# A change to a kernel

A Trainium2 kernel in raw Bass. Each change is traced through the code before it is run; then its result is given, and at the end why.

## The inputs

From the reference program:

~~~python
D_MODEL = 1024
BATCH = 1
SEQ = 256
DEPTH = 2
N_MIXERS = 3
D_FF = 2816
N_SUB = 3
EPS = 1e-6
A_HEADS = 8
A_DK = D_MODEL // A_HEADS
A_DV = D_MODEL // A_HEADS
A_CHUNK = 64
B_HEADS = 8
B_DH = D_MODEL // (2 * B_HEADS)
B_ROT = B_DH // 4
ROPE_THETA = 500000.0
Q_BLOCK = 128
C_WIDTH = 3
N_A = (DEPTH + 2) // N_MIXERS
N_B = (DEPTH + 1) // N_MIXERS
N_C = DEPTH // N_MIXERS
HEAD_DIM = 64
NSA_HEADS = 8
NSA_KV_GROUPS = 2
NSA_HPG = NSA_HEADS // NSA_KV_GROUPS
NSA_WIDTH = NSA_HEADS * HEAD_DIM
KV_WIDTH = NSA_KV_GROUPS * HEAD_DIM
CMP_BLOCK = 32
CMP_STRIDE = 16
CMP_HIDDEN = 128
SEL_BLOCK = 64
SEL_TOPK = 16
WINDOW = 512
GM_GROUPS = 8
GM_CHUNK = 128
GM_WIDTH = GM_GROUPS * HEAD_DIM
N_BRANCH = 2
ROPE_THETA_2 = 10000.0
NEG = -1e30
FORCE = 1e4
IN_SIZES = [NSA_WIDTH, 6 * KV_WIDTH, 3 * NSA_HEADS, 2 * GM_WIDTH, D_MODEL, D_MODEL]
IN_WIDTH = sum(IN_SIZES)
IN_SPLITS = np.cumsum(IN_SIZES)[:-1].tolist()
_drawn_inputs = setup_inputs
def setup_inputs(seed=0):
    out = dict(first_inputs(seed))
    for name, value in second_inputs(seed + 1).items():
        if name != "x":
            out[name + "_2"] = value
    return out
def setup_inputs(seed=0):
    import zlib
    import numpy as np
    out = dict(_drawn_inputs(seed))
    spreads = {}
    factors = {'a_onorm': 4.339,
     'b_qk_g': 5.111,
     'b_subln': 54.256,
     'cmp_pe_2': 52.242,
     'gm_ln_g_2': 61.268,
     'gm_ln_b_2': 69.567,
     'gm_bs_2': 46.308,
     'cmp_w1_2': 3.975,
     'cmp_w2_2': 3.597,
     'ffn_w_in_2': 3.253,
     'ffn_w_out_2': 3.278}
    for name, (base, spread) in spreads.items():
        noise = np.random.default_rng([zlib.crc32(name.encode()), seed]).standard_normal(out[name].shape)
        drawn = base * np.exp(spread * noise) if base else spread * noise
        out[name] = __import__('jax').numpy.asarray(drawn.astype(out[name].dtype))
    for name, factor in factors.items():
        out[name] = (out[name] * factor).astype(out[name].dtype)
    return out
~~~

## The kernel

This version passes the check below. Parts that the changes do not touch are left out, as marked.

~~~python
import math
from contextlib import ExitStack
import concourse.bass as bass
from concourse import mybir
F32 = mybir.dt.float32
F32R = mybir.dt.float32r
I32 = mybir.dt.int32
ACT = mybir.ActivationFunctionType
ALU = mybir.AluOpType
AX = mybir.AxisListType.X
P = 128
S = 256
NT = S // P
D = 1024
ND = D // P
F = 2816
CF = 256
NF = F // CF
PIECE = 2048
RING = 3
# ... lines 21 to 23 left out
MODS = 9 * ND
# ... lines 25 to 32 left out
C_ID = 0
# ... lines 34 to 49 left out
def whole(order, width=512):
# ... lines 51 to 55 left out
PIECES_C = (whole((512, 0)) + whole((1024,), 280) + whole((1816, 1304, 2328, 2840, 3352, 3864))
            + [(k0, C_IN + h * 512, 512) for h in range(2) for k0 in (0, 4)]
            + [(k0, C_OUT + h * 512, 512) for k0 in (0, 4) for h in range(2)])
class Tally:
    def __init__(self, **credits):
        self.n, self.i, self.per = dict(credits), None, {}
    def next(self, sem, by=1):
        name = label(sem)
        self.n[name] = self.n.get(name, 0) + by
        per = self.per.get(name, 0) if self.i is not None else 0
        return self.i * per + self.n[name] if per else self.n[name]
    def enter(self, i, per):
        self.i, self.per, self.before = i, {label(s): k for s, k in per}, dict(self.n)
    def leave(self, turns):
        for name in self.n:
            before, per = self.before.get(name, 0), self.per.get(name, 0)
            assert self.n[name] - before == per, (name, self.n[name] - before, per)
            self.n[name] = before + turns * per
        self.i, self.per = None, {}
def label(sem):
    return sem if isinstance(sem, str) else sem.name
def bc(ap, shape):
    return ap.broadcast_to(shape)
def build(nc, T, out, upto=99):
    with ExitStack() as ctx:
        def sb(name, shape, dt=F32):
            return ctx.enter_context(nc.sbuf_tensor(name, shape, dt))
        def sem(name):
            return ctx.enter_context(nc.semaphore(name))
        PY = ctx.enter_context(nc.psum_tensor("PY", [P, 4, 512], F32))
        GU = ctx.enter_context(nc.psum_tensor("GU", [P, 2, 512], F32))
        TM = ctx.enter_context(nc.psum_tensor("TM", [P, 2, 512], F32))
# ... lines 88 to 94 left out
        xH = sb("xH", [P, ND, S], F32R)
        xL = sb("xL", [P, ND, S], F32R)
# ... lines 97 to 101 left out
        gB = sb("gB", [P, D])
        cst = sb("cst", [P, C_END])
        M = sb("M", [P, ARENA])
        w2_ = sb("w2_", [P, 2, 64])
# ... lines 106 to 108 left out
        mod = sb("mod", [P, 4 * MODS])
# ... lines 110 to 115 left out
        turns_i = sb("turns_i", [P, NT, 8], I32)
        turns_f = sb("turns_f", [P, NT, 8])
        ang = sb("ang", [P, 2, NT, 8])
        wrap = sb("wrap", [P, 2, NT, 8])
        lam = sb("lam", [P, 8])
        ones = sb("ones", [P, 1])
# ... lines 122 to 128 stand in the diff
        diag = M[:, 2 * D:2 * D + NT * P].rearrange("p (t s) -> p t s", t=NT)
        start_ = [M[:, ARENA - (n + 1) * PIECE:ARENA - n * PIECE] for n in range(START_RING)]
        PT = PY[:, :, :].rearrange("p (t b) (d s) -> p t (b d) s", t=NT, s=P)
        xH2 = xH[:, :, :].rearrange("p (b d) s -> p b (d s)", d=2)
        xL2 = xL[:, :, :].rearrange("p (b d) s -> p b (d s)", d=2)
        ident = cst[:, C_ID:C_ID + P]
# ... lines 135 to 155 left out
        gates = M[:, 2720:2768].rearrange("p (t h c b) -> p t h c b", t=NT, h=4, c=2)
# ... lines 157 to 160 left out
        w1_ = [M[:, 5120:7168], M[:, 8192:10240]]
# ... lines 162 to 167 left out
        ws_ = M[:, 10240:11264].rearrange("p (g s) -> p g s", s=P)
        wsT = M[:, 11264:12288]
        yT = wsT
        ln_ = M[:, 12288:13312].rearrange("p (a n) -> p a n", a=2)
# ... lines 172 to 190 left out
        TMf = TM[:, :, :].rearrange("p b n -> p (b n)")
# ... lines 192 to 207 left out
        s_x = sem("s_x")
# ... lines 209 to 214 left out
        s_y = sem("s_y")
        s_xn = sem("s_xn")
        s_xt = sem("s_xt")
        s_modf0 = sem("s_modf0")
        s_modf1 = sem("s_modf1")
        s_xh = sem("s_xh")
# ... lines 221 to 226 stand in the diff
        s_h = sem("s_h")
        s_ht = sem("s_ht")
        s_hh = sem("s_hh")
        s_hl = sem("s_hl")
        s_out = sem("s_out")
        s_readA = sem("s_readA")
# ... lines 233 to 245 left out
        s_w1 = sem("s_w1")
        s_gm = sem("s_gm")
# ... lines 248 to 284 left out
        def _(sp):
            t = Tally()
            def load(src, words=PIECE):
                slot = t.next("piece") % RING
                sp.wait_ge(s_split, t.next(s_split))
                for g in range(2):
                    half = slice(g * words // 2, (g + 1) * words // 2)
                    sp.dma_start(raw[:, slot, half], src[:, half]).then_inc(s_raw[slot], 16)
            def load_up(l, j, c, q):
# ... lines 294 to 320 stand in the diff
                    load_ada(MIXER_CHUNKS[1], 0)
                    load_ada(MIXER_CHUNKS[1], 1)
            def load_start(c, q):
                n = t.next("start")
                slot = n % START_RING
                if n > START_RING:
                    sp.wait_ge(s_startfree, n - START_RING)
                sp.dma_start(start_[slot], T["ada_t"][2 * c + q]).then_inc(s_start[slot], 16)
            def load_cond(k):
                sp.dma_start(cond[:, :], T["cond"][k:k + 1, :].broadcast_to([P, D])).then_inc(s_cond, 16)
            def load_ada(c, q):
                v = T["ada_t"].rearrange("(c q) p n -> q p c n", q=2)
                slot = t.next("ada") % ADA_RING
                sp.wait_ge(s_adafree, t.next(s_adafree))
                sp.dma_start(ada[:, slot, :], v[q, :, bass.ds(c, 1), :].rearrange("p c n -> p (c n)")
                             ).then_inc(s_ada[slot], 16)
            def late_constants():
                sp.dma_start(cst[:, P:C_END], T["table"][:, P:C_END]).then_inc(s_late, 16)
                sp.dma_start(posi[:, :], T["positions"][0].rearrange("(t p) -> p t", p=P),
                             allow_slow_non_contiguous=True).then_inc(s_late, 16)
                for to, name in ((vb[:, :], "a_onorm"), (vb2[:, 0:P], "b_qk_g"), (vb2[:, P:2 * P], "b_subln"),
                                 (vb2[:, 2 * P:4 * P], "b_lam")):
                    n = to.shape[1]
                    sp.dma_start(to, T[name].rearrange(
                        "a n -> (a n)" if len(T[name].shape) == 2 else "a b n -> (a b n)").unsqueeze(0).broadcast_to(
                        [P, n])).then_inc(s_late, 16)
            def ffn(l, j):
                load_up(l, j, 0, 0)
                load_up(l, j, 0, 1)
                if (l, j) == (1, 2):
# ... lines 351 to 378 stand in the diff
            for c in range(ADA_FIRST):
                for q in range(2):
                    load_start(c, q)
                if c == 1:
                    sp.dma_start(x[:, :, :], T["x"][0].rearrange("(t p) d -> p t d", p=P)).then_inc(s_in, 16)
            for l, j in PHASES:
                if j != 1:
                    ffn(l, j)
# ... lines 387 to 401 stand in the diff
                             .rearrange("p (a n) -> p a n", a=2)).then_inc(s_late, 16)
            for i in range(NT):
                if len(PHASES) == 12:
                    sp.wait_ge(s_final, i + 1)
                else:
                    sp.wait_ge(s_x, NT * len(PHASES))
                sp.dma_start(out[0, i * P:(i + 1) * P, :], x[:, i, :]).then_inc(s_out, 16)
            sp.wait_ge(s_out, 16 * NT)
        @block.scalar
        def _(act):
            t = Tally(done=RING)
            def cut(words=PIECE, early=0):
                slot, to = t.next("piece") % RING, t.next("weights") % RING
                act.wait_ge(s_raw[slot], t.next(s_raw[slot], 32))
                act.wait_ge(s_eaten, t.next(s_eaten) - early)
                act.activation(wH[:, to, 0:words], raw[:, slot, 0:words], ACT.Copy).then_inc(s_high, 1)
            def cut_last():
# ... lines 419 to 421 left out
                act.activation(lastH[:, :], raw[:, slot, :], ACT.Copy).then_inc(s_high, 1)
            def root_table():
                act.activation(st[:, 7:8], ones[:, :], ACT.Sqrt)
            def squares(i, first=False):
                if first and i == 0:
                    act.wait_ge(s_in, 16)
                for h in range(2):
                    half = slice(h * 512, (h + 1) * 512)
                    if not first:
                        s = s_x if h else s_xs
# ... lines 432 to 438 left out
            def norm(l, j, before):
                m = (3 * l + j) * 3 * ND
# ... lines 441 to 443 left out
                for i in range(NT):
# ... lines 445 to 450 left out
                    def high(b):
                        act.activation(xH[:, 2 * b:2 * b + 2, toks], modf[:, i, 2 * b:2 * b + 2, :],
                                       ACT.Copy).then_inc(s_xh, 1)
                    def modulate(b):
                        for d in (2 * b, 2 * b + 1):
                            ins = act.activation(modf[:, i, d, :], PT[:, i, d, :], ACT.Identity,
                                                 bias=mod[:, m + d:m + d + 1], scale=scl[:, d:d + 1])
# ... lines 458 to 470 left out
            def silu_gate():
                act.wait_ge(s_eaten, t.next("done", 2))
                act.activation(sh[:, 0, :, :], GU[:, :, 0:CF], ACT.Silu).then_inc(s_silu, 1)
# ... lines 474 to 476 left out
            def hidden_high():
                act.wait_ge(s_ht, t.next(s_ht))
                act.activation(hH[:, :, :].rearrange("p f s -> p (f s)"), TM[:, 0, :], ACT.Copy).then_inc(s_hh, 1)
            def silu_tile(i):
                if i == 0:
                    act.wait_ge(s_up, t.next(s_up))
                else:
                    act.wait_ge(s_eaten, t.next("done", 2))
                act.activation(sh[:, 0, i, :], GU[:, i, 0:CF], ACT.Silu).then_inc(s_silu, 1)
            def high_tile(i):
                act.wait_ge(s_ht, t.next(s_ht))
                toks = slice(i * P, (i + 1) * P)
                act.activation(hHt[:, :, :] if i else hH[:, :, toks],
                               TM[:, 0, :].rearrange("p (f s) -> p f s", f=2)[:, :, toks], ACT.Copy).then_inc(s_hh, 1)
            def ffn(l, j, before):
# ... lines 492 to 496 left out
                def loop(count):
                    with act.Fori(0, count) as i:
                        t.enter(i, [("piece", 3), ("weights", 3), (s_eaten, 3), ("done", 3), (s_ht, 1)]
                                + [(s, 32) for s in s_raw])
                        cut()
                        hidden_high()
                        cut()
                        cut()
# ... lines 505 to 511 stand in the diff
                hidden_high()
                if (l, j) != PHASES[-1]:
                    cut(early=1)
                silu_tile(0)
                high_tile(0)
# ... lines 517 to 519 left out
                t.next("done", 2)
# ... lines 521 to 526 left out
            def evacuate(dst, src, func=ACT.Copy):
                act.wait_ge(s_eaten, t.next("done", 2))
# ... lines 529 to 532 left out
            def high_out(dst, src):
                act.wait_ge(s_ot, t.next(s_ot))
                act.activation(dst, src, ACT.Copy).then_inc(s_xh, 1)
            def hgrn():
# ... lines 537 to 541 left out
                for grp in range(2):
                    forget, query = (GUf, PAf) if grp else (PAf, GUf)
                    act.wait_ge(s_eaten, t.next("done", 2))
# ... lines 545 to 548 left out
                    act.wait_ge(s_eaten, t.next("done", 2))
# ... lines 550 to 575 left out
                t.next("done", 4)
            def high_bank(b):
                act.wait_ge(s_ot, t.next(s_ot))
                act.activation(xH2[:, b, :], PY[:, b, :], ACT.Copy).then_inc(s_xh, 1)
# ... lines 580 to 585 left out
            def weights_out(u, width):
                act.wait_ge(s_at, t.next(s_at))
                act.activation(aT[u % 2][:, 0:width], TM[:, u % 2, 0:width], ACT.Copy).then_inc(s_aT, 1)
            def diff():
# ... lines 590 to 595 left out
                for c in range(4):
                    banks = GUf if c % 2 == 0 else PAf
                    act.wait_ge(s_eaten, t.next("done", 2))
# ... lines 599 to 604 left out
                    act.activation(dst, TMf, ACT.Copy).then_inc(s_aT, 1)
# ... lines 606 to 623 left out
                t.next("done", 4)
            def turned(dst, src):
                act.wait_ge(s_ot, t.next(s_ot))
                act.activation(dst, src, ACT.Copy).then_inc(s_aT, 1)
            def nsa(l):
# ... lines 629 to 634 left out
                for j in range(2):
                    for two in range(2):
                        r = slice(64 * two, 64 * two + 64)
                        ins = act.activation(cT_[r, j, :, 0:32].rearrange("p n (g q) -> p n g q", g=2),
                                             src[r, j, two], ACT.Copy)
# ... lines 640 to 642 left out
                act.wait_ge(s_eaten, t.next("done", 6))
                act.activation(gates.rearrange("p t h c b -> p t (h c b)"), GU[:, :, 256:280],
# ... lines 645 to 648 left out
                for k in range(2):
                    chained(act.activation(pec[:, k:k + 1], PY[:, 2, 64 * k + 32:64 * k + 33], ACT.Copy))
# ... lines 651 to 675 left out
                for u in range(8):
                    act.wait_ge(s_at, t.next(s_at))
                    if u // 4:
                        act.activation(aT2[u % 2], TMf, ACT.Copy).then_inc(s_aT, 1)
                    else:
                        act.activation(aT2[u % 2][:, 0:512], TM[:, u % 2, :], ACT.Copy).then_inc(s_aT, 1)
# ... lines 682 to 687 left out
                    if u == 6:
                        act.activation(xH[:, 4:8, :].rearrange("p d s -> p (d s)"), yT, ACT.Copy).then_inc(s_xh, 1)
                    if u == 4:
                        act.wait_ge(s_o, t.next(s_o))
                        act.activation(yo_[:, 0, :], GU[:, 0, :], ACT.Copy).then_inc(s_readA, 1)
                act.wait_ge(s_o, t.next(s_o))
                act.activation(yo_[:, 1, :], GU[:, 1, :], ACT.Copy).then_inc(s_readA, 1)
# ... lines 695 to 702 left out
                t.next("done", 8)
# ... lines 704 to 708 left out
            for l, j in PHASES:
# ... lines 710 to 715 left out
                elif l == 0:
                    hgrn()
                elif l == 1:
# ... lines 719 to 727 left out
        def _(dve):
            t = Tally(done=RING)
# ... lines 730 to 732 left out
            def cut(words=PIECE):
                slot, to = t.next("piece") % RING, t.next("weights") % RING
                dve.wait_ge(s_high, t.next(s_high))
                dve.tensor_tensor(wL[:, to, 0:words], raw[:, slot, 0:words], wH[:, to, 0:words],
                                  ALU.subtract).then_inc(s_split, 1)
# ... lines 738 to 741 left out
            def products(q, piece, free):
                for b in range(2):
                    w = piece[:, b * D:(b + 1) * D]
                    ins = dve.tensor_tensor_reduce(w, w, cond[:, :], 1.0, 0.0, ALU.mult, ALU.add,
# ... lines 746 to 755 left out
            def ada_store(c, free, count):
                dve.wait_ge(free, count)
                at = 4 * c
                chained(dve.tensor_tensor(mod[:, bass.ds(at, 4)], acc[:, :], bT[:, bass.ds(at, 4)], ALU.add))
            def root(i):
                dve.wait_ge(s_ss, t.next(s_ss))
                dve.tensor_scalar(st[:, 2 + i:3 + i], ssq[:, 2 * i:2 * i + 1], ssq[:, 2 * i + 1:2 * i + 2], EPS,
                                  ALU.add, ALU.add).then_inc(s_var, 1)
                dve.wait_ge(s_sd, t.next(s_sd))
                chained(dve.reciprocal(rstd[:, i:i + 1], st[:, 4 + i:5 + i]))
            def columns(l, j):
                m = (3 * l + j) * 3 * ND
                g = 2 * ND + (3 * l + j) * ND
# ... lines 769 to 782 stand in the diff
                ada_store(c, s_adafree, t.next(s_adafree, 2))
            def output(i, h):
                half = slice(h * 512, (h + 1) * 512)
                chained(dve.tensor_tensor(xn[:, i, half], PY[:, 2 * i + h, :], gB[:, half], ALU.mult))
                dve.tensor_tensor(x[:, i, half], x[:, i, half], xn[:, i, half], ALU.add
                                  ).then_inc(s_x if h else s_xs, 1)
            def outputs_0(before):
                dve.wait_ge(s_gb, t.next(s_gb, 16))
# ... lines 791 to 795 left out
            def outputs_1(before, pieces):
                if before == "ffn":
                    dve.wait_ge(s_y, t.next(s_y))
                    t.next("done", pieces - 1)
                else:
                    dve.wait_ge(s_eaten, t.next("done", pieces - 1))
                output(1, 0)
                dve.wait_ge(s_eaten, t.next("done"))
                output(1, 1)
            def scaled_identity(i):
                dve.tensor_scalar(diag[:, i, :], ident, rstd[:, i:i + 1], None, ALU.mult).then_inc(s_xn, 1)
            def boundary(l, j, before, pieces):
                m = (3 * l + j) * 3 * ND
# ... lines 809 to 814 left out
                for i in range(NT):
# ... lines 816 to 820 left out
                    for b in range(2):
                        for d in (2 * b, 2 * b + 1):
                            ins = dve.tensor_scalar(modf[:, i, d, :], PT[:, i, d, :], scl[:, d:d + 1],
                                                    mod[:, m + d:m + d + 1], ALU.mult, ALU.add)
# ... lines 825 to 833 left out
            def hidden():
                dve.wait_ge(s_silu, t.next(s_silu))
                dve.tensor_tensor(sh[:, 1, :, :], sh[:, 0, :, :], GU[:, :, CF:2 * CF], ALU.mult).then_inc(s_h, 1)
            def hidden_low():
                dve.wait_ge(s_hh, t.next(s_hh))
                dve.tensor_tensor(hL[:, :, :].rearrange("p f s -> p (f s)"), TM[:, 0, :],
                                  hH[:, :, :].rearrange("p f s -> p (f s)"), ALU.subtract).then_inc(s_hl, 1)
            def hidden_tile(i):
                dve.wait_ge(s_silu, t.next(s_silu))
                dve.tensor_tensor(sh[:, 1, i, :], sh[:, 0, i, :], GU[:, i, CF:2 * CF], ALU.mult).then_inc(s_h, 1)
            def low_tile(i):
                dve.wait_ge(s_hh, t.next(s_hh))
                toks = slice(i * P, (i + 1) * P)
                dve.tensor_tensor(hLt[:, :, :] if i else hL[:, :, toks],
                                  TM[:, 0, :].rearrange("p (f s) -> p f s", f=2)[:, :, toks],
                                  hHt[:, :, :] if i else hH[:, :, toks], ALU.subtract).then_inc(s_hl, 1)
            def ffn(l, j):
# ... lines 851 to 854 left out
                c0, turns = ada_turns(l, j)
                def loop(count, with_ada):
                    with dve.Fori(0, count) as i:
                        per = [("piece", 3), ("weights", 3), (s_high, 3), (s_silu, 1), (s_hh, 1)]
                        if with_ada:
                            per += [("ada", 2), (s_dve, 1), (s_adafree, 2)] + [(s, 16) for s in s_ada]
                        t.enter(i, per)
                        cut()
                        if with_ada:
                            ada_products(0)
                            ada_products(1)
                            t.next(s_adafree, 2)
                        hidden_low()
                        cut()
                        cut()
                        hidden()
# ... lines 871 to 887 stand in the diff
                cut()
                hidden_low()
                cut_last()
                hidden_tile(0)
                if (l, j) != PHASES[-1]:
# ... lines 893 to 895 left out
            def head_norm(src, groups, width, spread, sq):
                dve.wait_ge(s_sq, t.next(s_sq))
                chained(dve.tensor_reduce(st8[:, 2, 0:groups], sq, AX, ALU.add))
                dve.tensor_scalar(st8[:, 0, 0:groups], st8[:, 2, 0:groups], 1.0 / width, EPS,
                                  ALU.mult, ALU.add).then_inc(s_hvar, 1)
                dve.wait_ge(s_hsd, t.next(s_hsd))
                chained(dve.reciprocal(st8[:, 3, 0:groups], st8[:, 1, 0:groups]))
                chained(dve.tensor_tensor(spread, src, bc(st8[:, 3, 0:groups].unsqueeze(2), [P, groups, width]),
# ... lines 904 to 907 left out
            def exponents(n, e):
# ... lines 909 to 923 left out
                dve.tensor_tensor(e4[:, :, 0, :], e4[:, :, 0, :], bc(b4[:, :, 1, 63:64], [P, 4, 64]), ALU.add)
                dve.tensor_tensor(e4[:, :, 3, :], e4[:, :, 3, :], bc(b4[:, :, 2, 63:64], [P, 4, 64]),
                                  ALU.add).then_inc(s_expo, 1)
# ... lines 927 to 932 left out
            def select(n):
                dve.wait_ge(s_gram, t.next(s_gram))
                src = (PBf if n % 2 == 0 else TMf).rearrange("p (h s) -> p h s", s=P)
                if n == 0:
                    ins = dve.tensor_tensor(att, src, bc(ident.unsqueeze(1), [P, 8, P]), ALU.mult)
                elif n < 8:
                    mask = cst[:, C_LEVEL + (n - 1) * P:C_LEVEL + n * P].bitcast(I32)
                    ins = dve.copy_predicated(att, bc(mask.unsqueeze(1), [P, 8, P]), src)
# ... lines 941 to 944 left out
            def hgrn():
# ... lines 946 to 949 left out
                for grp in range(2):
# ... lines 951 to 962 left out
                    chained(dve.tensor_tensor_scan(b_, cst[:, C_SCAN:C_SCAN + 4 * S], E[1], 0.0, ALU.mult, ALU.add))
# ... lines 964 to 979 left out
                    chained(dve.tensor_tensor(by_head(q_), by_head(q_), bc(vb[:, 0:P].unsqueeze(1), [P, 8, P]),
# ... lines 981 to 998 left out
            def lambda_and_angles():
                prod = wrap[:, :, :, :].rearrange("p a t n -> p (a t n)")
                for n in range(2):
                    at = 2 * P + n * P
                    chained(dve.tensor_tensor(vb2[:, at:at + 64], vb2[:, at:at + 64], vb2[:, at + 64:at + P], ALU.mult))
                    chained(dve.tensor_reduce(lam[:, n:n + 1], vb2[:, at:at + 64], AX, ALU.add))
# ... lines 1005 to 1007 left out
                chained(dve.tensor_tensor(raw_angle, bc(posf[:, :].unsqueeze(2), [P, NT, 8]),
                                          bc(cst[:, C_FREQ:C_FREQ + 8].unsqueeze(1), [P, NT, 8]), ALU.mult))
                chained(dve.tensor_scalar(turns_i[:, :, :], raw_angle, 1.0 / TWO_PI, None, ALU.mult))
                chained(dve.tensor_copy(turns_f[:, :, :], turns_i[:, :, :]))
                for part in (PI_A, PI_B, PI_C):
                    chained(dve.scalar_tensor_tensor(raw_angle, turns_f[:, :, :], -part, raw_angle,
                                                     ALU.mult, ALU.add))
                chained(dve.tensor_scalar(ang[:, 1, :, :], raw_angle, TWO_PI / 4, None, ALU.add))
                flat = ang[:, :, :, :].rearrange("p a t n -> p (a t n)")
                for op, edge, by in ((ALU.is_gt, TWO_PI / 2, -TWO_PI), (ALU.is_lt, -TWO_PI / 2, TWO_PI)):
                    chained(dve.tensor_scalar(prod, flat, edge, by, op, ALU.mult))
                    chained(dve.tensor_tensor(flat, flat, prod, ALU.add))
# ... lines 1020 to 1023 left out
            def mask_and_max(u, tile, banks):
                dve.wait_ge(s_score, t.next(s_score))
                src, dst, width = banks.rearrange("p (m s) -> p m s", s=S), p_[u % 2], P * (tile + 1)
                for m in range(4):
                    ins = dve.tensor_tensor_reduce(dst[:, m, 0:width], src[:, m, 0:width],
                                                   cst[:, C_CAUSAL + P - width:C_CAUSAL + P], 0.125, NEG,
                                                   ALU.add, ALU.max, stu[:, u % 2, 8 + m:9 + m])
# ... lines 1031 to 1033 left out
            def difference(u, tile):
# ... lines 1035 to 1044 left out
                for h in range(2):
                    ins = dve.scalar_tensor_tensor(a_[u % 2][:, h, 0:width], p_[u % 2][:, 2 + h, 0:width],
                                                   stt[:, 12 + h:13 + h], a_[u % 2][:, h, 0:width],
                                                   ALU.mult, ALU.add)
                ins.then_inc(s_a, 1)
            def rotate(x1, x2, cos, sin, y1, y2, tmp):
# ... lines 1051 to 1055 left out
                return dve.tensor_tensor(y2, tmp[2], tmp[3], ALU.add)
            def diff():
# ... lines 1058 to 1062 left out
                for c in range(4):
# ... lines 1064 to 1070 left out
                    chained(dve.tensor_tensor(q16, q16, bc(g.unsqueeze(1), [P, 16, 64]), ALU.mult))
                    rotate(q4[:, :, :, 0:8], q4[:, :, :, 8:16], bc(ang[:, 1, :, :].unsqueeze(2), shape),
                           bc(ang[:, 0, :, :].unsqueeze(2), shape), q4[:, :, :, 0:8], q4[:, :, :, 8:16],
# ... lines 1074 to 1098 left out
            def keys_rotated(src, branch):
# ... lines 1100 to 1102 left out
                chained(rotate(x4[:, :, :, 0:32], x4[:, :, :, 32:64], bc(cos2.unsqueeze(2), shape),
                               bc(sin2.unsqueeze(2), shape), d[:, :, :, 0, 0:32], d[:, :, :, 0, 32:64], tmp))
                return dve.tensor_copy(d[:, :, :, 1, :], d[:, :, :, 0, :])
            def gated(u, tile):
# ... lines 1107 to 1110 left out
                gate = gates[:, tile, 2 * g:2 * g + 2, :, 1 + b].rearrange("p h c -> p c h")
                pairs = lambda a: a.rearrange("p (c h) -> p c h", c=2)
                chained(dve.tensor_tensor(pairs(stt[:, 12:16]), pairs(stt[:, 8:12]), gate, ALU.mult))
# ... lines 1114 to 1119 left out
            def nsa(l):
                cut()
                dve.wait_ge(s_eaten, t.next("done", 2))
                for i in range(NT):
                    dve.tensor_copy(cd_[:, i], bc(GU[:, i, 0:256].rearrange("p (m n) -> p m n", n=64).unsqueeze(2),
# ... lines 1125 to 1133 left out
                dve.wait_ge(s_eaten, t.next("done", 2))
# ... lines 1135 to 1148 left out
                t.next("done", 2)
# ... lines 1150 to 1159 left out
                chained(rotate(kv[:, 0:2, 0:32], kv[:, 0:2, 32:64],
                               bc(cst[0:NCMP, C_CCOS:C_CCOS + 32].unsqueeze(1), shape),
                               bc(cst[0:NCMP, C_CSIN:C_CSIN + 32].unsqueeze(1), shape),
                               kcd[0:NCMP, :, 0, 0:32], kcd[0:NCMP, :, 0, 32:64], [kct[0:NCMP, n] for n in range(4)]))
                dve.tensor_copy(kcd[0:NCMP, :, 1, :], kcd[0:NCMP, :, 0, :]).then_inc(s_kc, 1)
                dve.wait_ge(s_gm, 48 * (l - 1))
                dve.tensor_tensor(ws_, ws_, bc(cst[:, C_TRIL:C_TRIL + P].unsqueeze(1), [P, 8, P]),
# ... lines 1167 to 1172 left out
                dve.tensor_scalar(mv_[:, :, 1], mv_[:, :, 1], EPS, None, ALU.add).then_inc(s_bnv, 1)
# ... lines 1174 to 1181 left out
                chained(dve.tensor_tensor(vg_, vg_, bc(ln_[:, 0:1, :], [P, NT, 512]), ALU.mult))
                dve.tensor_tensor(vg_, vg_, bc(ln_[:, 1:2, :], [P, NT, 512]), ALU.add).then_inc(s_vn, 1)
# ... lines 1184 to 1189 left out
                at = 2 * ND + 12 * ND + (l - 2) * 8
                chained(dve.tensor_tensor(y4, p4, bc(cols[:, at:at + 8].unsqueeze(1).unsqueeze(3), [P, NT, 8, 64]),
                                          ALU.add))
# ... lines 1193 to 1195 left out
                for c in range(2):
                    for i in range(NT):
                        ins = dve.tensor_scalar(pc_[:, c, 4 * i:4 * i + 4, :],
                                                TM[:, c, 64 * i:64 * i + 64].rearrange("p (m n) -> p m n", n=16
# ... lines 1200 to 1202 left out
                masked = lambda at, i: bc(cst[:, at + i * NCMP:at + (i + 1) * NCMP].unsqueeze(1), [P, 4, NCMP])
                for c in range(2):
                    for i in range(NT):
                        ins = dve.tensor_tensor(pc_[:, c, 4 * i:4 * i + 4, :], pc_[:, c, 4 * i:4 * i + 4, :],
                                                masked(C_CMPN, i), ALU.add)
                chained(ins)
                spread = lambda k: bc(st8[:, k, 0:16].unsqueeze(2), [P, 16, NCMP])
# ... lines 1210 to 1213 left out
                chained(dve.tensor_reduce(st8[:, 1, 0:16], pcf, AX, ALU.add))
                chained(dve.reciprocal(st8[:, 2, 0:16], st8[:, 1, 0:16]))
                for c in range(2):
                    view = lambda k: st8[:, k, 8 * c:8 * c + 8].rearrange("p (t h) -> p t h", t=NT)
                    ins = dve.tensor_tensor(view(3), view(2), gates[:, :, :, c, 0], ALU.mult)
# ... lines 1219 to 1236 left out
                for h in range(2):
                    cols_h = slice(h * 512, (h + 1) * 512)
                    dve.wait_ge(s_eaten, t.next("done", 14 if h == 0 else 2))
                    dve.tensor_tensor(xn[:, :, cols_h], (TM if h else GU)[:, :, :], sg_[0][:, :, cols_h], ALU.mult)
# ... lines 1241 to 1243 left out
                    dve.tensor_tensor(xn[:, :, cols_h], xn[:, :, cols_h], y_, ALU.add).then_inc(s_merged, 1)
# ... lines 1245 to 1250 left out
            def out_norm(tile):
# ... lines 1252 to 1254 left out
                dve.tensor_tensor(by_head(on_[tile]), by_head(on_[tile]), bc(vb2[:, P:2 * P].unsqueeze(1),
# ... lines 1256 to 1267 left out
                    root(c - 2)
                    scaled_identity(c - 2)
            before, pieces = None, 0
            for l, j in PHASES:
                if before is None:
                    cut()
# ... lines 1274 to 1281 stand in the diff
                    hgrn()
                elif l == 1:
                    diff()
                else:
                    nsa(l)
                before = "mixer" if j == 1 else "ffn"
                pieces = 3 * NF if j != 1 else PIECES[l] - (22 if l > 1 else 0)
            outputs_0(before)
            if len(PHASES) == 12:
                dve.wait_ge(s_late, 16 * (N_LATE + 1))
                fg = ln_.rearrange("p a n -> p (a n)")
# ... lines 1293 to 1300 left out
        def _(pe):
            t = Tally(s_split=RING)
            def times_three(outs, aH, aL, wh, wl, first, last):
                n = len(outs)
                for i in range(n):
                    pe.matmul(outs[i], aH, wh[i], start=first, stop=False)
# ... lines 1307 to 1311 left out
            def turn_x(i):
                pe.wait_ge(s_xn, t.next(s_xn))
                for d in range(ND):
# ... lines 1315 to 1317 left out
            def norm_and_first(by_tile=False):
                turn_x(0)
                slots = [t.next("piece") % RING for _ in range(2)]
                for i in range(NT):
                    toks = slice(i * P, (i + 1) * P)
                    for d in range(ND):
# ... lines 1324 to 1328 left out
                        ins = times_three([GU[:, i, :]], xH[:, d, toks], xL[:, d, toks], [wH[:, slot, b]],
                                          [wL[:, slot, b]], d == 0, d == ND - 1)
                        if i == 1 and d % 4 == 3:
                            ins.then_inc(s_eaten, 1)
                        if by_tile and i == 0 and d == ND - 1:
# ... lines 1334 to 1336 left out
            def up(q):
                by_token([GU[:, i, :] for i in range(NT)], q)
            def turn_hidden():
                for i in range(NT):
                    for f in range(2):
                        ins = pe.transpose(TM[:, 0, f * S + i * P:f * S + (i + 1) * P],
                                           sh[:, 1, i, f * P:(f + 1) * P], ident)
                ins.then_inc(s_ht, 1)
            def down_tile(i, slot, first):
                for f in range(2):
                    a = slice(i * P, (i + 1) * P)
                    halves = [slice(f * D + h * 512, f * D + (h + 1) * 512) for h in range(2)]
                    ins = times_three([PY[:, 2 * i + h, :] for h in range(2)], hH[:, f, a], hL[:, f, a],
                                      [wH[:, slot, b] for b in halves], [wL[:, slot, b] for b in halves],
                                      first and f == 0, False)
                return ins
            def down(first):
                slot = t.next("piece") % RING
                pe.wait_ge(s_split, t.next(s_split))
                pe.wait_ge(s_hl, t.next(s_hl))
                down_tile(0, slot, first)
                down_tile(1, slot, first).then_inc(s_eaten, 1)
# ... lines 1359 to 1367 left out
            def turn_tile(i):
                for f in range(2):
                    ins = pe.transpose(TM[:, 0, f * S + i * P:f * S + (i + 1) * P], sh[:, 1, i, f * P:(f + 1) * P], ident)
                ins.then_inc(s_ht, 1)
            def ffn(l, j):
                norm_and_first(True)
                def loop(count):
                    with pe.Fori(0, count) as i:
                        t.enter(i, [("piece", 3), (s_split, 3), (s_h, 1), (s_hl, 1)])
                        pe.wait_ge(s_h, t.next(s_h))
                        up(0)
                        turn_hidden()
                        up(1)
                        down(False)
                    t.leave(count)
                slot = t.next("piece") % RING
                pe.wait_ge(s_split, t.next(s_split))
                pe.wait_ge(s_h, t.next(s_h))
                token_tile(GU[:, 0, :], 0, slot, 0)
                pe.wait_ge(s_h, t.next(s_h))
                token_tile(GU[:, 1, :], 0, slot, 1).then_inc(s_eaten, 1)
# ... lines 1389 to 1395 stand in the diff
                ups, downs = t.next("piece") % RING, t.next("piece") % RING
                pe.wait_ge(s_split, t.next(s_split))
                token_tile(GU[:, 0, :], 1, ups, 0).then_inc(s_up, 1)
                pe.wait_ge(s_split, t.next(s_split))
                pe.wait_ge(s_hl, t.next(s_hl))
                down_tile(0, downs, False)
                pe.wait_ge(s_h, t.next(s_h))
# ... lines 1403 to 1407 left out
                pe.wait_ge(s_h, t.next(s_h))
# ... lines 1409 to 1412 left out
            def token_tile(bank, q, slot, i, width=512, tiles=(0, ND - 1)):
# ... lines 1414 to 1419 left out
            def by_token(banks, q, width=512, tiles=(0, ND - 1)):
# ... lines 1421 to 1424 left out
            def by_channel(banks, q):
                slot = t.next("piece") % RING
                pe.wait_ge(s_split, t.next(s_split))
                for k in range(4):
                    d = 4 * q + k
                    for n in range(4):
# ... lines 1431 to 1435 left out
                        ins = pe.matmul(o, wL[:, slot, w], xH[:, d, :], start=False, stop=(d == ND - 1),
# ... lines 1437 to 1448 left out
            def hgrn():
# ... lines 1450 to 1459 left out
                for grp in range(2):
# ... lines 1461 to 1490 left out
                    for h in range(4):
                        c = slice((4 * grp + h) * P, (4 * grp + h + 1) * P)
                        pe.matmul(TM[:, 0, h * P:(h + 1) * P], att[:, 2 * h, :], v_[:, 0, c], start=True, stop=True)
                        pe.matmul(TM[:, 1, h * P:(h + 1) * P], att[:, 2 * h + 1, :], v_[:, 1, c],
                                  start=True, stop=False)
                        ins = pe.matmul(TM[:, 1, h * P:(h + 1) * P], attX[:, h, :], v_[:, 0, c],
# ... lines 1497 to 1503 left out
                    for h in range(4):
                        for i in range(NT):
                            ins = pe.transpose((GUf if grp else PBf)[:, h * S + i * P:h * S + (i + 1) * P],
                                               q_[:, i * 512 + h * P:i * 512 + (h + 1) * P], ident)
# ... lines 1508 to 1510 left out
            def scores(u, tile, keys, heads, queries=qT, double=True):
# ... lines 1512 to 1514 left out
                for n, h in enumerate(heads):
# ... lines 1516 to 1520 left out
            def turn_weights(u, tile, maps):
                pe.wait_ge(s_a, t.next(s_a))
                for h in range(2):
                    for k in range(tile + 1):
                        n = h * (tile + 1) + k
                        ins = pe.transpose(TM[:, u % 2, n * P:(n + 1) * P], a_[u % 2][:, h, k * P:(k + 1) * P], ident)
                ins.then_inc(s_at, 1)
            def diff():
# ... lines 1529 to 1543 left out
                for u in range(8):
# ... lines 1545 to 1551 left out
                    for n, h in enumerate(heads(u)):
# ... lines 1553 to 1561 left out
                for d in range(ND):
                    for i in range(NT):
                        ins = pe.transpose(PYt[:, d, i * P:(i + 1) * P], on_[i][:, d * P:(d + 1) * P], ident)
# ... lines 1565 to 1570 left out
            def turn_chunk(c):
# ... lines 1572 to 1576 left out
                for h in range(4):
                    for i in range(NT):
                        ins = pe.transpose(TMf[:, h * S + i * P:h * S + (i + 1) * P],
                                           qk_[:, i * 512 + h * P:i * 512 + (h + 1) * P], ident)
                ins.then_inc(s_ot, 1)
            def turn_tiles(dst, src):
                for d in range(4):
                    for i in range(NT):
                        ins = pe.transpose(dst[:, d * S + i * P:d * S + (i + 1) * P], src(i, d), ident)
                ins.then_inc(s_ot, 1)
            def nsa(l):
# ... lines 1588 to 1600 left out
                pe.wait_ge(s_w1, 48 * (l - 1))
                for j in range(2):
                    for n in range(16):
                        w = w1_[j][:, n * P:(n + 1) * P]
# ... lines 1605 to 1610 left out
                for j in range(2):
                    for g in range(2):
                        m = 2 * j + g
                        ins = pe.matmul(PY[0:NCMP, 3, m * 64:(m + 1) * 64], hc_[:, j, g * NCMP:(g + 1) * NCMP],
                                        w2_[:, j, :], start=True, stop=True)
# ... lines 1616 to 1622 left out
                for g in range(2):
                    ins = pe.transpose(PY[:, 2, g * 16:g * 16 + NCMP],
                                       kcd[0:NCMP, g].rearrange("p c n -> p (c n)"), ident[0:NCMP, 0:NCMP])
# ... lines 1626 to 1750 left out
def kernel(**inputs):
# ... lines 1752 to 1766 left out
    def packed(w, pieces):
        rows = w.reshape(ND, P, -1)
# ... lines 1769 to 1783 left out
    for name, a in given.items():
        arrays[f"in_{name}"] = a
        tensors[name] = nc.dram_tensor(f"in_{name}", a.shape, mybir.dt.from_np(a.dtype), kind="ExternalInput").ap()
    tensors["gates"] = nc.dram_tensor("gates", (12, D), F32, kind="Internal").ap()
# ... lines 1788 to 1791 left out
~~~

## The check

Each version is built for the chip and then run in the instruction-level simulator with its race detector on. The run must end, and the outputs must be finite and agree with the reference within bounds. A version can fail by a data race, a semaphore race, a deadlock, NaN or inf, wrong values, a read of memory that it has not written, or a refusal by the build. The simulator fills memory that was never written with NaN and refuses most reads of bytes that still belong to an earlier tile.

## Change 1, to the kernel above

~~~diff
--- before.py
+++ after.py
@@ -122,7 +122,8 @@
         st = sb("st", [P, 8])
         rstd = sb("rstd", [P, NT])
         scl = sb("scl", [P, ND])
-        gcol = sb("gcol", [P, ND])
+        gcol = sb("gcol", [P, 2 * ND])
+        gT = sb("gT", [2 * ND, P])
         acc = sb("acc", [P, 4])
         ssq = sb("ssq", [P, 2 * NT])
         modf = M[:, 0:2 * D].rearrange("p (t d s) -> p t d s", t=NT, d=ND)
@@ -221,6 +222,8 @@
         s_xl = sem("s_xl")
         s_scl = sem("s_scl")
         s_gcol = sem("s_gcol")
+        s_gt = sem("s_gt")
+        s_grow = sem("s_grow")
         s_gd = sem("s_gd")
         s_gb = sem("s_gb")
         s_silu = sem("s_silu")
@@ -294,27 +297,38 @@
                 load(T["up_w"][l, j // 2, q][bass.ds(c, 1)].rearrange("c p n -> p (c n)"))
             def load_down(l, j, c):
                 load(T["down_w"][l, j // 2][bass.ds(c, 1)].rearrange("c p n -> p (c n)"))
-            def gate_out():
-                n = t.next("gate")
-                sp.wait_ge(s_gcol, n)
-                sp.dma_start(T["gates"][n - 1].rearrange("(d p) -> p d", p=P), gcol[:, :],
-                             allow_slow_non_contiguous=True).then_inc(s_gd, 16)
-            def gate_in():
-                n = t.next("gate", 0)
-                sp.wait_ge(s_gd, 16 * n)
-                if n > 1:
-                    sp.wait_ge(s_x, NT * (n - 1))
-                sp.dma_start(gB[:, :], T["gates"][n - 1:n].broadcast_to([P, D])).then_inc(s_gb, 16)
+            def gate_out(l, j):
+                sp.wait_ge(s_grow, t.next(s_grow))
+                n, rows = 3 * l + j, 2 if j == 0 else 1
+                sp.dma_start(T["gates"][n:n + rows].rearrange("n (d p) -> (n d) p", p=P), gT[0:rows * ND, :]
+                             ).then_inc(s_gd, 16)
+            def gate_in(l, j):
+                n = 3 * l + j
+                sp.wait_ge(s_gd, 16 * (2 * l + (j + 1) // 2 + (j == 0)))
+                if n:
+                    sp.wait_ge(s_x, NT * n)
+                sp.dma_start(gB[:, :], T["gates"][n:n + 1].broadcast_to([P, D])).then_inc(s_gb, 16)
+            def load_compression(i):
+                sp.wait_ge(s_x, NT * (3 * i + 7))
+                for k in range(2):
+                    sp.dma_start(w1_[k], T["cmp_w1"][i, k]).then_inc(s_w1, 16)
+                sp.dma_start(w2_[:, :, :], T["cmp_w2_2"][i].rearrange("j f d -> f j d")).then_inc(s_w1, 16)
+            def load_spatial(i):
+                sp.dma_start(ws_, T["gm_ws"][i].rearrange("t (g s) -> t g s", s=P)).then_inc(s_gm, 16)
+                for k, name in enumerate(("gm_ln_g_2", "gm_ln_b_2")):
+                    sp.dma_start(ln_[:, k, :], T[name][i].unsqueeze(0).broadcast_to([P, 512])).then_inc(s_gm, 16)
             def load_mixer(w, pieces, l):
                 at = 0
                 for n, (k0, lo, width) in enumerate(pieces):
                     if l == 0 and n == 16:
                         load_ada(MIXER_CHUNKS[0], 0)
                         load_ada(MIXER_CHUNKS[0], 1)
-                    if n == 6:
-                        gate_out()
                     if n == 10:
-                        gate_in()
+                        gate_in(l, 1)
+                    if l > 1 and n == 4:
+                        load_compression(l - 2)
+                    if l > 1 and n == 7:
+                        load_spatial(l - 2)
                     load(w[:, at:at + 4 * width], 4 * width)
                     at += 4 * width
                 if l == 0:
@@ -351,28 +365,30 @@
                     sp.wait_ge(s_adafree, ADA_RING + 2 * 32)
                     load_cond(1)
                 c0, turns = ada_turns(l, j)
-                def loop(first, count, with_ada):
+                def loop(first, count, with_ada, c=c0):
                     with sp.Fori(0, count) as i:
                         t.enter(i, [(s_split, 3), ("piece", 3), (s_adafree, 2 * with_ada), ("ada", 2 * with_ada)])
                         load_up(l, j, first + i, 0)
                         if with_ada and (l, j) == (2, 2):
                             sp.wait_ge(s_x, NT * (3 * l + 2))
                         if with_ada:
-                            load_ada(c0 + i, 0)
+                            load_ada(c + i, 0)
                         load_up(l, j, first + i, 1)
                         if with_ada:
-                            load_ada(c0 + i, 1)
+                            load_ada(c + i, 1)
                         load_down(l, j, first + i - 1)
                     t.leave(count)
-                if turns:
+                if (l, j) == (0, 0):
+                    loop(1, 5, 1)
+                    late_constants()
+                    loop(6, turns - 5, 1, c0 + 5)
+                elif turns:
                     loop(1, turns, 1)
-                if (l, j) == (0, 0):
-                    late_constants()
                 if turns < NF - 1:
                     loop(1 + turns, NF - 1 - turns, 0)
-                gate_out()
+                gate_out(l, j)
                 load_down(l, j, NF - 1)
-                gate_in()
+                gate_in(l, j)
             load_cond(0)
             sp.dma_start(vec[:, :], T["vec_cols"]).then_inc(s_const, 16)
             sp.dma_start(ident, T["table"][:, C_ID:C_ID + P]).then_inc(s_const, 16)
@@ -387,15 +403,7 @@
                 elif l < 2:
                     load_mixer(T["ab"[l] + "_w"], (PIECES_A, PIECES_B)[l], l)
                 else:
-                    i = l - 2
-                    sp.wait_ge(s_x, NT * (3 * l - 1))
-                    for k in range(2):
-                        sp.dma_start(w1_[k], T["cmp_w1"][i, k]).then_inc(s_w1, 16)
-                    sp.dma_start(w2_[:, :, :], T["cmp_w2_2"][i].rearrange("j f d -> f j d")).then_inc(s_w1, 16)
-                    sp.dma_start(ws_, T["gm_ws"][i].rearrange("t (g s) -> t g s", s=P)).then_inc(s_gm, 16)
-                    for k, name in enumerate(("gm_ln_g_2", "gm_ln_b_2")):
-                        sp.dma_start(ln_[:, k, :], T[name][i].unsqueeze(0).broadcast_to([P, 512])).then_inc(s_gm, 16)
-                    load_mixer(T["c_w"][i], PIECES_C, l)
+                    load_mixer(T["c_w"][l - 2], PIECES_C, l)
             if len(PHASES) == 12:
                 sp.wait_ge(s_x, NT * 11)
                 sp.dma_start(ln_, T["final_g_2"].unsqueeze(0).broadcast_to([P, D])
@@ -505,7 +513,16 @@
                         silu_gate()
                         t.next("done")
                     t.leave(count)
-                loop(NF - 2)
+                loop(NF - 3)
+                cut()
+                hidden_high()
+                rows = 2 * ND if j == 0 else ND
+                act.wait_ge(s_gt, t.next(s_gt))
+                act.activation(gT[0:rows, :], TM[0:rows, 1, 0:P], ACT.Copy).then_inc(s_grow, 1)
+                cut()
+                cut()
+                silu_gate()
+                t.next("done")
                 cut()
                 cut()
                 cut_last()
@@ -769,14 +786,16 @@
                 dve.scalar_tensor_tensor(scl[:, :], mod[:, m + ND:m + 2 * ND], 1.0, cols[:, g:g + ND],
                                          ALU.add, ALU.mult).then_inc(s_scl, 1)
                 dve.wait_ge(s_scl, t.next(s_scl))
-            def gate_column(l, j):
-                m = (3 * l + j) * 3 * ND
-                factor = 0.5 if j != 1 else 1.0
-                gate = mod[:, m + 2 * ND:m + 3 * ND]
-                if l < 2:
-                    dve.tensor_scalar(gcol[:, :], gate, 1.0, factor, ALU.add, ALU.mult).then_inc(s_gcol, 1)
-                else:
-                    dve.tensor_scalar(gcol[:, :], gate, factor, None, ALU.mult).then_inc(s_gcol, 1)
+            def gate_columns(l, j):
+                for k in range(2 if j == 0 else 1):
+                    m = (3 * l + j + k) * 3 * ND
+                    factor = 1.0 if k else 0.5
+                    gate, to = mod[:, m + 2 * ND:m + 3 * ND], gcol[:, k * ND:(k + 1) * ND]
+                    if l < 2:
+                        ins = dve.tensor_scalar(to, gate, 1.0, factor, ALU.add, ALU.mult)
+                    else:
+                        ins = dve.tensor_scalar(to, gate, factor, None, ALU.mult)
+                ins.then_inc(s_gcol, 1)
             def chunk(c):
                 ada_products(0)
                 ada_products(1)
@@ -871,17 +890,14 @@
                         if with_ada:
                             ada_store(c0 + i, s_adafree, t.next(s_adafree, 0))
                     t.leave(count)
-                done = 0
-                if l == 0:
-                    loop(2, 1)
-                    done, c0 = 2, c0 + 2
-                gate_column(l, j)
-                more = min(turns, NF - 2) - done
-                if more:
-                    loop(more, 1)
-                    done, c0 = done + more, c0 + more
-                if done < NF - 2:
-                    loop(NF - 2 - done, 0)
+                loop(NF - 3, turns > 0)
+                gate_columns(l, j)
+                if turns == NF - 1:
+                    c0 = c0 + NF - 3
+                    loop(1, 1)
+                    c0 = c0 + 1
+                else:
+                    loop(1, 0)
                 cut()
                 if turns == NF - 1:
                     chunk(c0)
@@ -1274,8 +1290,6 @@
                 if before != "ffn":
                     cut()
                 boundary(l, j, before, pieces)
-                if j == 1:
-                    gate_column(l, j)
                 if j != 1:
                     ffn(l, j)
                 elif l == 0:
@@ -1389,7 +1403,15 @@
                 turn_hidden()
                 up(1)
                 down(True)
-                loop(NF - 3)
+                loop(NF - 4)
+                pe.wait_ge(s_h, t.next(s_h))
+                up(0)
+                turn_hidden()
+                rows = 2 * ND if j == 0 else ND
+                pe.wait_ge(s_gcol, t.next(s_gcol))
+                pe.transpose(TM[0:rows, 1, 0:P], gcol[:, 0:rows], ident).then_inc(s_gt, 1)
+                up(1)
+                down(False)
                 pe.wait_ge(s_h, t.next(s_h))
                 up(0)
                 turn_hidden()
~~~

### Trace

**Step 1. The hunks in order.**
- Buffers: `gcol` grows to [P, 16]; `gT` [16, 128] is new.
- Semaphores: `s_gt` and `s_grow` are new.
- SP: `gate_out(l, j)` waits on `s_grow` and stores one or two rows of `T["gates"]` from `gT`. `gate_in(l, j)` has a closed-form count on `s_gd`. The compression and spatial loads move into `load_mixer` at n == 4 and n == 7.
- SP ffn: `late_constants()` now stands between two loops of phase (0,0), and `loop` takes a chunk base `c`.
- SP phases: the old loads ahead of `load_mixer` go.
- ACT: the ffn loop has NF-3 turns. One unrolled turn copies TM bank 1 to `gT`.
- DVE: `gate_columns` writes one or two column groups. The loops become NF-3 plus 1. The call for j == 1 goes.
- PE: the loop has NF-4 turns. One unrolled turn transposes `gcol` into TM bank 1.

**Step 2. Is the new transpose legal?** `pe.transpose(TM[0:rows, 1, 0:P], gcol[:, 0:rows], ident)` takes [128, 16] or [128, 8] and gives [16, 128] or [8, 128], fp32, from partition 0, 512 bytes in one bank. ACT copies it into `gT[0:rows, :]` at the same partitions. A 4-byte transpose lands as addressed. Shapes and memories agree.

**Step 3. Does the transpose collide in PSUM?** In the ffn, `hidden_high` and `hidden_low` read `TM[:, 0, :]`, bank 0. The new write is in bank 1, and the Trainium skill makes the hazard one of bank and quadrant ("PSUM — Partial Sum Buffer"). ACT reads bank 1 only after `s_gt`, which rides on the transpose itself. No printed ffn access of another engine touches bank 1.

**Step 4. Do the turn counts agree?** NF = 11. PE handles the first turn, then 7 loop turns, then one unrolled turn: up chunk 9 and down chunk 8. ACT runs 8 loop turns and one unrolled. DVE runs 8 and `loop(1, ...)`. All three make nine turns, as NF-2 did before. The unrolled ACT turn keeps cut, `hidden_high`, cut, cut, `silu_gate`, `t.next("done")`.

**Step 5. Can the gate handshake deadlock?** DVE increments `s_gcol` after 8 turns, needing nothing from the ninth. PE waits for it in the ninth turn after `turn_hidden()`. ACT waits on `s_gt` after `hidden_high`. SP reaches `gate_out` after its loop has issued up chunk 10 and down chunk 9, beyond what the ninth turn consumes. No cycle appears there.

**Step 6. Are the gate columns ready?** Chunk c fills columns 4c to 4c+3. The wait `ADA_RING + 2 * 32` at (1,2) means 32 ring chunks before it; with 36 chunks for l < 2, four come at the start. Two mixer chunks leave ten for each of (0,0), (0,2), (1,0). In (0,0), eight turns store chunks 4 to 11. Gate (0,0) is columns 16:24, chunks 4 and 5; gate (0,1) is columns 40:48, chunks 10 and 11. Both are ready, the second pair just in time. In (0,2) the turns store 16 to 23, and gate columns 64:72 are chunks 16 and 17. In (1,0), chunks 26 to 33 include 28 and 29 of gate (1,1).

**Step 7. What of phases with fewer turns?** DVE now takes eight chunks, or ten if `turns == NF - 1`. SP issues exactly `turns`. The remaining 36 chunks fit as 10, 10, 8, 8, for instance, but `ada_turns` is left out. This stays open, and concerns only phase (1,2) and later.

**Step 8. Does the DRAM row written match the row read?** For (0,0), n = 0 and rows = 2, so DRAM rows 0 and 1 are written from gT rows 0:16. For (0,2), n = 2 and one row is written. `gate_in(l, j)` reads row 3l+j. The indices agree.

**Step 9. Does each `s_gd` count cover the row it guards?** The stores are (0,0), (0,2), (1,0), (1,2), and so on, each `.then_inc(s_gd, 16)`. The wait is `16 * (2 * l + (j + 1) // 2 + (j == 0))`.
- (0,0): 0 + 0 + 1, waits 16. One store has been issued; right.
- (0,1): 0 + 1 + 0, waits 16; right.
- (0,2): 3 // 2 is 1, plus 0, waits 16. Two stores have been issued, so 32 is needed.
- (1,0): 2 + 0 + 1, waits 48; right.
- (1,2): waits 48 where 64 is needed.

So in (0,2) the wait was already met in phase (0,0).

**Step 10. Does anything else order that pair?** The (0,2) sequence on SP is the DMA `gates[2] <- gT[0:8]`, then `load_down(l, j, NF - 1)`, then `gate_in`. `load_down` waits on `s_split`, raised by DVE cuts that do not depend on the gate store. The remaining wait is `s_x` at `NT * n` = 4, the output of phase (0,1), which precedes this ffn. The same queue does not help: the Trainium skill, "DMA: Bandwidth & Descriptors", says a DMA reading what an earlier one wrote must have that DMA's completion semaphore waited on before it is issued. The write and the broadcast read of row 2 of `gates` are unordered on every schedule.

**Step 11. Does the missing wait expose `gT` too?** After the (0,2) store, SP next waits on `s_gd` in `gate_in` of (1,0), for 48. ACT's copy into `gT` in (1,0) comes before that, since the store it enables is part of the 48. The (0,2) store's read of `gT` is therefore not ordered with ACT's overwrite either. The store of (0,0) is safe, because 16 was awaited before (0,2) began.

**Step 12. Moved loads.** `load_compression(0)` waits `s_x` at 14, the output of (2,0), instead of 10. That output needs only the previous phase's pieces and the mixer's first, loaded before n == 4, so a stall at n == 4 clears. `load_spatial` follows on the same queue behind that wait. PE waits `s_w1` at 48 per layer, three DMAs of 16, which matches. Other users of those `M` ranges are partly left out.

**Step 13. Weighing.** The earliest and certain fault is the `s_gd` count for j == 2: phase (0,2) reads DRAM `gates` row 2 with nothing ordering it after the write. The `gT` overwrite in (1,0) follows from the same count. The possible mismatch of ada turns would come later still. The race detector is expected to report a data race on `gates`.

Verdict before the run: it fails with a data race (chance of passing: 4 in 100).

### Result

The version failed with a data race.

~~~text
RaceCondition: Single-core race (core 0)
READ(gates) without proper synchronization with prior op WRITE(gates) that updates s_gd to 32, but this READ only waited on s_gd >= 16. Both are SDMA packets (numbered per (queue, engine) ring, over the whole run, in the order their producers registered them): prior is packets on HWDGE queue of SP (qSPDynamicHW) engines 0,1,2,3,4,5,6,7 (#235 on engine 0); current is packets on HWDGE queue of SP (qSPDynamicHW) engines 0,1,2,3,4,5,6,7,8,9,10,11,12,13,14,15 (#238 on engine 0): the two DMAs spray these bytes over their engines differently (or the simulator does not know which engine moves which by [cut]
Prior Instruction I-380 :  SP DMACopy wait:S[s_grow]>=2 out=[dt.float32@gates_set+2048:[[128, 8], [1, 128]]] in=[dt.float32@gT_set:[[128, 8], [1, 128]]] queue=qSPDynamicHW mode=Copy oob_is_err=True cce_op=AluOpType.bypass single_packet=False ant_dge_precooked=True  update:S[s_gd]+=16
Current Instruction I-386 :  SP DMACopy wait:S[s_x]>=4 out=[dt.float32@gB_set:[[1024, 128], [1, 1024]]] in=[dt.float32@gates_set+2048:[[0, 128], [1, 1024]]] queue=qSPDynamicHW mode=Copy oob_is_err=True cce_op=AluOpType.bypass single_packet=False ant_dge_precooked=True  update:S[s_gb]+=16
~~~

## Trying a fix

Step 9 found this fault: I-386 is phase (0,2)'s read of `gates` row 2, and its `s_gd >= 16` stops short of the 32 that I-380, the second store, brings. The same count repairs (1,2), which needs 64, and step 11's `gT`.

~~~diff
--- before.py
+++ after.py
@@ -305,5 +305,5 @@
             def gate_in(l, j):
                 n = 3 * l + j
-                sp.wait_ge(s_gd, 16 * (2 * l + (j + 1) // 2 + (j == 0)))
+                sp.wait_ge(s_gd, 16 * (2 * l + 1 + j // 2))
                 if n:
                     sp.wait_ge(s_x, NT * n)
~~~

The counts become 16, 16, 32 for layer 0 and 48, 48, 64 for layer 1, up to 128 for the eighth store. Each wait covers a store already issued, so it adds no deadlock. It also ends the read of `gT` before the next ACT copy. The remaining risk lies later: the left-out `ada_turns` against the fixed eight DVE turns, and the moved compression loads. Neither has shown a visible fault. Chance of passing: 82 in 100.

The patched version passed the check.

The run confirms the store count in the simulator; the patched version was not run on a chip. The patch cures the fault and gives up no part of the change; the new wait is one that the read needs. "step 11's `gT`" named no fault: that overwrite was already ordered. "fixed eight DVE turns" is too narrow: DVE takes ten chunks where `turns == NF - 1`, and none where `turns` is 0. No other printed place needs mending.

## Why change 1 failed

The deciding rule is in the Trainium skill's page "DMA: Bandwidth & Descriptors": one queue does not order a DMA's read after an earlier DMA's write; the full completion count does. A chip could therefore load into `gB` what row 2 of `gates` held before the store. Before the change, one store per phase and `sp.wait_ge(s_gd, 16 * n)` kept the awaited count equal to the stores issued.

The trace in hindsight. The verdict before the run was right. Steps 9 and 10 decided it and hold: the first counted the stores, the second closed the other orderings.

Step 11, repeated in step 13, goes too far in calling the `gT` overwrite in (1,0) unordered. The outputs of (0,2) wait on `s_gb`, and ACT's copy into `gT` in (1,0) comes after those outputs. The message puts the store on engines 0 to 7 and the later `gB` load on engines 0 to 15 of the same queue. Within one ring a later packet's write comes after an earlier packet's read, so full completion of the load implies that the store has finished reading `gT`. In the patched version the wait before the `gB` load orders the pair directly.

Step 7 leaves out that `loop(NF - 3, turns > 0)` takes no chunk where `turns` is 0. Steps 6 and 7 rested partly on left-out lines (`MIXER_CHUNKS`, `ada_turns`), and step 12 on unprinted users of `M`. The pass of the patched version settles those doubts for the simulator.

To carry over. When a change merges several DMA stores into fewer and replaces a running count by a closed form, tabulate the stores issued against the awaited value for every phase index. Do not count on the shared queue to order one DMA's read after an earlier DMA's write.
